# Reordering of the Pool, Scalar and Vector instruction streams in the mixer's pipelined tile step: gating, residual, attention-output copy, layer-norm statistics and convolution taps

A Trainium2 kernel in raw Bass, reviewed for correctness before it was run.

## The reference

~~~python
import math
import jax, jax.numpy as jnp
from jax import lax
import numpy as np
D_MODEL = 1024
BATCH = 1
SEQ = 2048
DEPTH = 1
DEC_BATCH = 1
DEC_SEQ = 64
PAST_LEN = 1024
CHUNK = 64
N_HEADS = 8
N_KV_HEADS = 2
HEAD_DIM = 64
Q_GROUP = N_HEADS // N_KV_HEADS
ATTN_WIDTH = N_HEADS * HEAD_DIM
KV_WIDTH = N_KV_HEADS * HEAD_DIM
WINDOW = 128
WINDOW_CHUNKS = WINDOW // CHUNK
CONV_CH = D_MODEL // 2
CONV_K = 31
MIX_WIDTH = ATTN_WIDTH + CONV_CH
IN_WIDTH = ATTN_WIDTH + 2 * KV_WIDTH + 2 * CONV_CH
N_BUCKETS = 32
MAX_DISTANCE = 128
N_GROUPS = 4
EXPERTS_PER_GROUP = 4
N_EXPERTS = N_GROUPS * EXPERTS_PER_GROUP
TOP_K = 2
D_EXPERT = D_MODEL // 4
ALPHA = (2 * DEPTH) ** 0.25
BETA = (8 * DEPTH) ** -0.25
LN_EPS = 1e-5
NEG_INF = -1e30
kernel_name = "hybrid_swa_conformer_hmoe_stream_step"
def layer_norm(x, g, b):
    xf = x.astype(jnp.float32)
    mu = jnp.mean(xf, -1, keepdims=True)
    xc = xf - mu
    var = jnp.mean(xc * xc, -1, keepdims=True)
    return (xc * lax.rsqrt(var + LN_EPS) * g.astype(jnp.float32) + b.astype(jnp.float32)).astype(x.dtype)
def t5_bucket(rel):
    nb = N_BUCKETS // 2
    max_exact = nb // 2
    ret = jnp.where(rel > 0, nb, 0)
    n = jnp.abs(rel)
    large = max_exact + (jnp.log(jnp.maximum(n, 1).astype(jnp.float32) / max_exact)
                         / math.log(MAX_DISTANCE / max_exact) * (nb - max_exact)).astype(jnp.int32)
    large = jnp.minimum(large, nb - 1)
    return ret + jnp.where(n < max_exact, n, large)
def relative_bias(rel, table):
    b = table[t5_bucket(rel)].astype(jnp.float32)
    tq, tk = rel.shape
    return jnp.transpose(b, (2, 0, 1)).reshape(N_KV_HEADS, Q_GROUP, tq, tk)
def sink_attention(q, k, v, bias, mask, sinks):
    logits = jnp.einsum('bcqkgd,bcskd->bckgqs', q, k).astype(jnp.float32) + bias
    logits = jnp.where(mask[None, :, None, None], logits, NEG_INF)
    sink = sinks.astype(jnp.float32).reshape(1, 1, N_KV_HEADS, Q_GROUP, 1, 1)
    m = jnp.maximum(jnp.max(logits, -1, keepdims=True), sink)
    p = jnp.exp(logits - m)
    probs = p / (jnp.sum(p, -1, keepdims=True) + jnp.exp(sink - m))
    out = jnp.einsum('bckgqs,bcskd->bcqkgd', probs.astype(v.dtype), v)
    b_, c_, tq = out.shape[:3]
    return out.reshape(b_, c_, tq, ATTN_WIDTH)
def banded_window_attention(q, k, v, table, sinks):
    B, T = q.shape[:2]
    nc = T // CHUNK
    qc = q.reshape(B, nc, CHUNK, N_KV_HEADS, Q_GROUP, HEAD_DIM)
    pad = jnp.zeros((B, WINDOW_CHUNKS, CHUNK, N_KV_HEADS, HEAD_DIM), k.dtype)
    kp = jnp.concatenate([pad, k.reshape(B, nc, CHUNK, N_KV_HEADS, HEAD_DIM)], 1)
    vp = jnp.concatenate([pad, v.reshape(B, nc, CHUNK, N_KV_HEADS, HEAD_DIM)], 1)
    kb = jnp.concatenate([kp[:, w:w + nc] for w in range(WINDOW_CHUNKS + 1)], axis=2)
    vb = jnp.concatenate([vp[:, w:w + nc] for w in range(WINDOW_CHUNKS + 1)], axis=2)
    tk = (WINDOW_CHUNKS + 1) * CHUNK
    key_chunk = jnp.arange(nc)[:, None] - WINDOW_CHUNKS + jnp.arange(WINDOW_CHUNKS + 1)[None, :]
    mask = jnp.repeat(key_chunk >= 0, CHUNK, axis=1)[:, None, :]
    rel = jnp.arange(tk)[None, :] - WINDOW - jnp.arange(CHUNK)[:, None]
    bias = relative_bias(rel, table)
    out = sink_attention(qc, kb, vb, bias, mask, sinks)
    return out.reshape(B, T, ATTN_WIDTH)
def cached_window_attention(q, k, v, cache_k, cache_v, table, sinks):
    L = cache_k.shape[1]
    T = q.shape[1]
    kf = jnp.concatenate([cache_k, k], 1)
    vf = jnp.concatenate([cache_v, v], 1)
    rel = jnp.arange(L + T)[None, :] - L - jnp.arange(T)[:, None]
    bias = relative_bias(rel, table)
    mask = jnp.ones((1, T, L + T), bool)
    out = sink_attention(q[:, None], kf[:, None], vf[:, None], bias, mask, sinks)[:, 0]
    return out, kf[:, -L:], vf[:, -L:]
def conformer_conv(a, g, hist, w_dw, b_dw, ln_g, ln_b):
    u = a * jax.nn.sigmoid(g)
    up = jnp.concatenate([hist, u], 1)
    y = lax.conv_general_dilated(up, w_dw[:, None, :], window_strides=(1,), padding='VALID',
                                 dimension_numbers=('NWC', 'WIO', 'NWC'),
                                 feature_group_count=CONV_CH) + b_dw
    y = jax.nn.silu(layer_norm(y, ln_g, ln_b))
    return y, up[:, -(CONV_K - 1):]
def hier_moe(h, w_group, b_group, w_erouter, b_erouter, w_gate, w_up, w_down):
    B, T, D = h.shape
    hf = h.reshape(-1, D)
    gl = (hf @ w_group).astype(jnp.float32) + b_group.astype(jnp.float32)
    gidx = jnp.argmax(gl, -1)
    pg = jnp.take_along_axis(jax.nn.softmax(gl, -1), gidx[:, None], -1)
    el = jnp.einsum('nd,dge->nge', hf, w_erouter).astype(jnp.float32) + b_erouter.astype(jnp.float32)
    el = jnp.take_along_axis(el, gidx[:, None, None], axis=1)[:, 0]
    tv, ti = lax.top_k(el, TOP_K)
    wk = jax.nn.softmax(tv, -1) * pg
    eidx = gidx[:, None] * EXPERTS_PER_GROUP + ti
    combine = jnp.einsum('nk,nke->ne', wk, jax.nn.one_hot(eidx, N_EXPERTS, dtype=jnp.float32)).astype(h.dtype)
    hg = jnp.einsum('nd,edf->nef', hf, w_gate)
    hu = jnp.einsum('nd,edf->nef', hf, w_up)
    act = jax.nn.silu(hg) * hu * combine[:, :, None]
    return jnp.einsum('nef,efd->nd', act, w_down).reshape(B, T, D)
def trunk_layer(x, c, hist_k, hist_v, hist_conv, table, p, prompt):
    (w_ada, b_ada, w_in, sinks, w_dw, b_dw, cln_g, cln_b, w_out, ln1_g, ln1_b,
     w_group, b_group, w_erouter, b_erouter, w_gate, w_up, w_down, ln2_g, ln2_b) = p
    B, T, _ = x.shape
    mod = jax.nn.silu(c) @ w_ada + b_ada
    sh1, sc1, g1, sh2, sc2, g2 = [m[:, None, :] for m in jnp.split(mod, 6, -1)]
    h = x * (1 + sc1) + sh1
    proj = h @ w_in
    o1 = ATTN_WIDTH
    o2 = o1 + KV_WIDTH
    o3 = o2 + KV_WIDTH
    o4 = o3 + CONV_CH
    q = proj[..., :o1].reshape(B, T, N_KV_HEADS, Q_GROUP, HEAD_DIM) * (HEAD_DIM ** -0.5)
    k = proj[..., o1:o2].reshape(B, T, N_KV_HEADS, HEAD_DIM)
    v = proj[..., o2:o3].reshape(B, T, N_KV_HEADS, HEAD_DIM)
    a = proj[..., o3:o4]
    g = proj[..., o4:]
    if prompt:
        attn = banded_window_attention(q, k, v, table, sinks)
        new_k, new_v = k[:, -WINDOW:], v[:, -WINDOW:]
        hist_conv = jnp.zeros((B, CONV_K - 1, CONV_CH), x.dtype)
    else:
        attn, new_k, new_v = cached_window_attention(q, k, v, hist_k, hist_v, table, sinks)
    conv, new_conv = conformer_conv(a, g, hist_conv, w_dw, b_dw, cln_g, cln_b)
    mix = jnp.concatenate([attn, conv], -1) @ w_out
    x = layer_norm(ALPHA * x + (1 + g1) * mix, ln1_g, ln1_b)
    h2 = x * (1 + sc2) + sh2
    ff = hier_moe(h2, w_group, b_group, w_erouter, b_erouter, w_gate, w_up, w_down)
    x = layer_norm(ALPHA * x + (1 + g2) * ff, ln2_g, ln2_b)
    return x, new_k, new_v, new_conv
def setup_inputs(seed: int = 0) -> dict:
    key = jax.random.key(seed)
    ks = jax.random.split(key, 32)
    f32 = jnp.float32
    def nrm(k, shape, s):
        return jax.random.normal(k, shape, f32) * s
    L_C = min(WINDOW, PAST_LEN)
    return {
        "x_prompt": nrm(ks[0], (BATCH, SEQ, D_MODEL), 1.0),
        "x_sample": nrm(ks[1], (DEC_BATCH, DEC_SEQ, D_MODEL), 1.0),
        "cache_attn_k": nrm(ks[2], (DEPTH, DEC_BATCH, L_C, N_KV_HEADS, HEAD_DIM), 1.0),
        "cache_attn_v": nrm(ks[3], (DEPTH, DEC_BATCH, L_C, N_KV_HEADS, HEAD_DIM), 1.0),
        "state_conv": nrm(ks[4], (DEPTH, DEC_BATCH, CONV_K - 1, CONV_CH), 0.5),
        "c_prompt": nrm(ks[5], (BATCH, D_MODEL), 1.0),
        "c_sample": nrm(ks[6], (DEC_BATCH, D_MODEL), 1.0),
        "rel_bias": nrm(ks[7], (N_BUCKETS, N_HEADS), 0.5),
        "w_ada": nrm(ks[8], (DEPTH, D_MODEL, 6 * D_MODEL), 0.1 * D_MODEL ** -0.5),
        "b_ada": nrm(ks[9], (DEPTH, 6 * D_MODEL), 0.01),
        "w_in": nrm(ks[10], (DEPTH, D_MODEL, IN_WIDTH), D_MODEL ** -0.5),
        "attn_sinks": nrm(ks[11], (DEPTH, N_HEADS), 0.5),
        "w_dw": nrm(ks[12], (DEPTH, CONV_K, CONV_CH), CONV_K ** -0.5),
        "b_dw": nrm(ks[13], (DEPTH, CONV_CH), 0.01),
        "conv_ln_g": 1.0 + nrm(ks[14], (DEPTH, CONV_CH), 0.01),
        "conv_ln_b": nrm(ks[15], (DEPTH, CONV_CH), 0.01),
        "w_out": nrm(ks[16], (DEPTH, MIX_WIDTH, D_MODEL), BETA * MIX_WIDTH ** -0.5),
        "ln1_g": 1.0 + nrm(ks[17], (DEPTH, D_MODEL), 0.01),
        "ln1_b": nrm(ks[18], (DEPTH, D_MODEL), 0.01),
        "w_group": nrm(ks[19], (DEPTH, D_MODEL, N_GROUPS), D_MODEL ** -0.5),
        "b_group": nrm(ks[20], (DEPTH, N_GROUPS), 0.01),
        "w_erouter": nrm(ks[21], (DEPTH, D_MODEL, N_GROUPS, EXPERTS_PER_GROUP), D_MODEL ** -0.5),
        "b_erouter": nrm(ks[22], (DEPTH, N_GROUPS, EXPERTS_PER_GROUP), 0.01),
        "w_gate": nrm(ks[23], (DEPTH, N_EXPERTS, D_MODEL, D_EXPERT), D_MODEL ** -0.5),
        "w_up": nrm(ks[24], (DEPTH, N_EXPERTS, D_MODEL, D_EXPERT), D_MODEL ** -0.5),
        "w_down": nrm(ks[25], (DEPTH, N_EXPERTS, D_EXPERT, D_MODEL), BETA * D_EXPERT ** -0.5),
        "ln2_g": 1.0 + nrm(ks[26], (DEPTH, D_MODEL), 0.01),
        "ln2_b": nrm(ks[27], (DEPTH, D_MODEL), 0.01),
    }
def reference(x_prompt, x_sample, cache_attn_k, cache_attn_v, state_conv, c_prompt, c_sample,
              rel_bias, w_ada, b_ada, w_in, attn_sinks, w_dw, b_dw, conv_ln_g, conv_ln_b, w_out,
              ln1_g, ln1_b, w_group, b_group, w_erouter, b_erouter, w_gate, w_up, w_down,
              ln2_g, ln2_b):
    yp, ys = x_prompt, x_sample
    pks, pvs, pcs, sks, svs, scs = [], [], [], [], [], []
    for l in range(DEPTH):
        p = (w_ada[l], b_ada[l], w_in[l], attn_sinks[l], w_dw[l], b_dw[l], conv_ln_g[l], conv_ln_b[l],
             w_out[l], ln1_g[l], ln1_b[l], w_group[l], b_group[l], w_erouter[l], b_erouter[l],
             w_gate[l], w_up[l], w_down[l], ln2_g[l], ln2_b[l])
        yp, pk, pv, pc = trunk_layer(yp, c_prompt, None, None, None, rel_bias, p, True)
        ys, sk, sv, sc = trunk_layer(ys, c_sample, cache_attn_k[l], cache_attn_v[l], state_conv[l],
                                     rel_bias, p, False)
        pks.append(pk); pvs.append(pv); pcs.append(pc)
        sks.append(sk); svs.append(sv); scs.append(sc)
    new_k_prompt = jnp.stack(pks)
    new_v_prompt = jnp.stack(pvs)
    new_conv_prompt = jnp.stack(pcs)
    new_k_sample = jnp.stack(sks)
    new_v_sample = jnp.stack(svs)
    new_conv_sample = jnp.stack(scs)
    return (yp, ys, new_k_prompt, new_v_prompt, new_conv_prompt, new_k_sample, new_v_sample, new_conv_sample)
_drawn_inputs = setup_inputs
def setup_inputs(seed=0):
    import zlib
    import numpy as np
    out = dict(_drawn_inputs(seed))
    spreads = {}
    factors = {'b_ada': 3.669,
     'attn_sinks': 8.0,
     'b_dw': 8.0,
     'conv_ln_g': 8.0,
     'conv_ln_b': 8.0,
     'ln1_g': 3.753,
     'ln1_b': 3.333,
     'b_group': 8.0,
     'b_erouter': 8.0,
     'ln2_g': 5.556,
     'ln2_b': 6.234}
    for name, (base, spread) in spreads.items():
        noise = np.random.default_rng([zlib.crc32(name.encode()), seed]).standard_normal(out[name].shape)
        drawn = base * np.exp(spread * noise) if base else spread * noise
        out[name] = __import__('jax').numpy.asarray(drawn.astype(out[name].dtype))
    for name, factor in factors.items():
        out[name] = (out[name] * factor).astype(out[name].dtype)
    return out
~~~

## The kernel before

This version passed the check below.

Parts that the change does not touch are left out, as marked.

~~~python
import math
from contextlib import ExitStack
import numpy as np
import concourse.bass as bass
from concourse import mybir
F32 = mybir.dt.float32
F16 = mybir.dt.float16
I32 = mybir.dt.int32
ALU = mybir.AluOpType
ACT = mybir.ActivationFunctionType
AX = mybir.AxisListType
P = 128
D = 1024
KD = D // P
SEQ = 2048
SMP = 64
HEADS = 8
KV = 2
GROUP = HEADS // KV
HD = 64
AW = HEADS * HD
KVW = KV * HD
CH = 512
CB = CH // P
TAPS = 31
HIST = TAPS - 1
INW = AW + 2 * KVW + 2 * CH
WIN = 128
CHUNK = 64
NBUCKET = 32
MAXDIST = 128
NG = 4
EPG = 4
NE = NG * EPG
DE = 256
KE = DE // P
NR = NG + NE
ALPHA = 2.0 ** 0.25
EPS = 1e-5
EPS_SCALED = EPS / (ALPHA * ALPHA)
NEG = -1e30
W_SCALE = 64.0
TILES = 1 + SEQ // P
TOKENS = SEQ + SMP
SLOT_TILES = (2 * TOKENS + NE * (P - 1)) // P
LOOP_FROM = 4
WEIGHT_RING = 4
NREL = 384
# ... lines 49 to 88 left out
def build(nc, a):
    hidden2 = nc.dram_tensor("hidden2", [TOKENS, D], F32)
    normed1 = nc.dram_tensor("normed1", [TOKENS, D], F32)
    expert_rows = nc.dram_tensor("expert_rows", [SLOT_TILES * P, D], F32)
    vec_rows = nc.dram_tensor("vec_rows", [6, 2, D], F32)
    bias_rows = nc.dram_tensor("bias_rows", [HEADS, NREL], F32)
    with ExitStack() as keep:
        def kept(name, shape, dt=F32):
            return keep.enter_context(nc.sbuf_tensor(name, shape, dt))
        K = {
            "ident": kept("ident", [P, P]),
            "mhalf": kept("mhalf", [P, 1]),
            "waited": keep.enter_context(nc.semaphore("waited")),
# ... lines 102 to 110 left out
        with ExitStack() as mixer:
            def held(name, shape, dt=F32):
                return mixer.enter_context(nc.sbuf_tensor(name, shape, dt))
            M = {
# ... lines 115 to 135 left out
        F = {
            "rows": kept("final_rows", [P, 4, D]),
            "x1": kept("x1", [P, 2, D]),
            "rows_loaded": keep.enter_context(nc.semaphore("final_rows_loaded")),
            "x1_loaded": [keep.enter_context(nc.semaphore(f"x1_loaded{n}")) for n in range(len(X1_GROUPS))],
        }
        with ExitStack() as ring:
            def held(name, shape, dt=F32):
                return ring.enter_context(nc.sbuf_tensor(name, shape, dt))
            W = {
                "gate_up": held("w_gate_up_ring", [P, WEIGHT_RING, KD, 2, DE]),
                "down": held("w_down_ring", [P, WEIGHT_RING, KE, D]),
                "loaded": [ring.enter_context(nc.semaphore(f"w_loaded{n}")) for n in range(WEIGHT_RING)],
# ... lines 149 to 153 left out
ADA_COLS = 256
ADA_QUARTERS = D // ADA_COLS
ADA_BLOCK = ADA_COLS // 4
ADA_FIRST = 2 * ADA_QUARTERS
ADA_LATER = [(v, q) for v in (2, 3, 4, 5) for q in range(ADA_QUARTERS)]
ADA_SLOTS = {"scores": {0: 0, 1: 2, 2: 5}, "router": {1: 3, 2: 6}, "turned": {0: 1, 1: 4, 2: 7}}
ADA_RING = 3
RAW_RING = 3
# ... lines 162 to 172 left out
def setup(nc, a, K, M, vec_rows, bias_rows):
    with ExitStack() as ctx:
        def sb(name, shape, dt=F32):
            return ctx.enter_context(nc.sbuf_tensor(name, shape, dt))
        sems = []
        def sem(name):
            sems.append(nc.alloc_semaphore(name))
# ... lines 180 to 195 left out
        ps_t = ctx.enter_context(nc.psum_tensor("ps_setup_t", [P, 4, P], F32))
        ps_u = ctx.enter_context(nc.psum_tensor("ps_setup_u", [P, 4, P], F32))
        ps_b = ctx.enter_context(nc.psum_tensor("ps_setup_b", [P, 512], F32))
        ps_mod = [ctx.enter_context(nc.psum_tensor(f"ps_mod{n}", [P, 512], F32)) for n in range(2)]
# ... lines 200 to 240 left out
        with nc.Block() as block:
# ... lines 242 to 388 left out
            def _(dve):
# ... lines 390 to 394 left out
                for part, at in enumerate((C_SAMPLE, C_PROMPT)):
                    dve.tensor_copy(c_tiled[:, :, part * SMP:(part + 1) * SMP],
                                    c_silu[:, at:at + KD].rearrange("p (k r) -> p k r", r=1).to_broadcast([P, KD, SMP])).then_inc(c_ready, 1)
                dve.tensor_scalar(M["cols"][:, CLN_G:B_DW], M["cols"][:, CLN_G:B_DW], 0.5, None, ALU.mult).then_inc(sink_ready, 1)
                dve.wait_ge(small_loaded, 16 * 9)
                dve.tensor_scalar(M["nsink"][:], M["sink"][:], -1.0, None, ALU.mult).then_inc(sink_ready, 1)
# ... lines 401 to 419 left out
TURNS = [("y", 0, 2), ("z", 0, 2), ("q", 0, 0), ("k", 0, 0), ("h2", 0, 3), ("h2", 1, 3),
         ("p", 0, 1), ("p", 1, 1), ("p", 2, 1), ("p", 3, 1), ("u", 0, 0), ("x", 0, -1), ("x", 1, -1)]
PROJ_BANK = {"q": 1, "kv": 0, "g": 2, "a": 1}
OUT_BANK = {"lg": 0, "pv": 2, "out0": 0, "out1": 1}
# ... lines 424 to 440 left out
def mix(nc, a, K, M, vec_rows, hidden2, normed1):
    with ExitStack() as ctx:
        def sb(name, shape, dt=F32):
            return ctx.enter_context(nc.sbuf_tensor(name, shape, dt))
        def sem(name):
            return ctx.enter_context(nc.semaphore(name))
# ... lines 447 to 474 left out
        turn = [ctx.enter_context(nc.psum_tensor(f"turn{n}", [P, 4, P], F32)) for n in range(2)]
        y_sum = ctx.enter_context(nc.psum_tensor("y_sum", [P, CB, P], F32))
        score = [ctx.enter_context(nc.psum_tensor(f"score{n}", [P, 2, 2 * P], F32)) for n in range(2)]
        bank = [ctx.enter_context(nc.psum_tensor(f"bank{n}", [P, 512], F32)) for n in range(3)]
# ... lines 479 to 553 left out
        PB = {name: bank[n] for name, n in PROJ_BANK.items()}
        OB = {name: bank[n] for name, n in OUT_BANK.items()}
# ... lines 556 to 561 left out
        def turn_bank(name, n):
            return turn[[(x, y) for x, y, _ in TURNS].index((name, n)) % 2]
        def values_in(n):
            return OB["pv"][:].rearrange("p (g q) -> p g q", g=GROUP)[:, :, :n]
        TAP_OPS = TAPS * CB
        LAST = (0, TILES - 1)
        NEXT_LAST = (0, TILES - 2)
        def conv_cache(smp):
            return u_out if smp else x_h[:, 1, 0:CH]
        def is_last(j):
            return j is not None and j[1] == TILES - 1
        def is_next_last(j):
            return j is not None and j[1] == TILES - 2
        TAP_CUTS = (10, 12, 13, 15, 22, 26, 28)
        FEWER_CUTS = (10, 12, 13, 15, 20, 23, 25)
        POOL_TAPS = 4
        FEWER = TAPS - POOL_TAPS
# ... lines 579 to 583 left out
        with nc.Block() as block:
            @block.sync
            def _(sp):
# ... lines 587 to 608 left out
                def step(i):
# ... lines 610 to 622 left out
                    if is_tile(i, 2):
                        for h in range(12, 14):
                            load_ada(h)
                        sp.wait_ge(mod_stored, 16 * 8)
                        sp.dma_start(rows[:, 2, :], row(2, 1)).then_inc(gate_row_loaded, 16)
                        for h in range(14, 16):
                            load_ada(h)
# ... lines 630 to 644 left out
                    if is_tile(i, 3):
                        sp.wait_ge(gated, 2)
                        sp.dma_start(rows[:, 2, :], row(2, 0)).then_inc(gate_row_loaded, 16)
                    if (j := lagged(i, 3)) is not None:
                        n = rows_of(j)
# ... lines 650 to 675 left out
            def _(pool):
                def modulate(j):
# ... lines 678 to 683 left out
                    pool.tensor_tensor(x_h[:n, p, :], x_h[:n, p, :], rows[:n, 1, :], ALU.add).then_inc(h_ready, 1)
                def taps(j):
                    p, n = j[1] % 2, rows_of(j)
                    pool.wait_ge(uT_ready, count(1, j, 1))
                    if j[1] >= 2:
                        pool.wait_ge(carried, count(3, j, -3))
                    if j[1] == 1:
                        pool.wait_ge(cache_stored["sample"], 16 * 4)
                    else:
                        pool.wait_ge(taps_done, count(TAP_OPS, j))
                    total = u_out[:].rearrange("p (c t) -> p c t", c=CB)[:, :, :n]
                    for x in range(POOL_TAPS):
                        u = M["uT"][:, p, :, FEWER + x:FEWER + x + n]
                        w = M["w_dw"][:, :, FEWER + x:FEWER + x + 1].to_broadcast([P, CB, n])
                        if x == 0:
                            pool.tensor_tensor(total, u, w, ALU.mult).then_inc(pool_taps, 1)
                        else:
                            pool.wait_ge(pool_taps, shared_before(j) * POOL_TAPS + x)
                            pool.tensor_tensor(tap[:, :, :n], u, w, ALU.mult).then_inc(tap_ready, 1)
                            pool.wait_ge(tap_ready, shared_before(j) * (POOL_TAPS - 1) + x)
                            pool.tensor_tensor(total, tap[:, :, :n], total, ALU.add).then_inc(pool_taps, 1)
                def step(i):
                    if (j := lagged(i, 1)) is not None and shared_taps(j):
                        taps(j)
                    if (j := lagged(i, 2)) is not None:
                        n = rows_of(j)
                        pool.wait_ge(y_stats, count(3, j, 3))
                        pool.tensor_tensor(y_small[:n, 1:2], y_small[:n, 0:1], mhalf[:n, :], ALU.pow).then_inc(y_rstd_ready, 1)
                    if (j := lagged(i, 3)) is not None:
                        n = rows_of(j)
                        pool.wait_ge(res_loaded, count(16, j, 16))
                        halves = [slice(h * 512, (h + 1) * 512) for h in range(2)]
                        if is_tile(j, 0):
                            pool.wait_ge(gate_row_loaded, 16)
                        if is_last(j):
                            halves = []
                        for h, cols in enumerate(halves):
                            pool.wait_ge(out_copied, count(2, j, h + 1))
                            pool.tensor_tensor(v1[:n, cols], v1[:n, cols], rows[:n, 2, cols], ALU.mult).then_inc(gated, 1)
                        for h, cols in enumerate(halves):
                            pool.wait_ge(gated, count(2, j, h + 1))
                            pool.tensor_tensor(v1[:n, cols], v1[:n, cols], x_res[:n, cols], ALU.add).then_inc(residual_added, 1)
                    if (j := lagged(i, 3)) is not None:
                        n = rows_of(j)
                        pool.wait_ge(l_stats, count(4, j, 4))
                        pool.tensor_tensor(l_small[:n, 1:2], l_small[:n, 0:1], mhalf[:n, :], ALU.pow).then_inc(l_rstd_ready, 1)
                        pool.wait_ge(n1_ready, count(1, j, 1))
                        if is_tile(j, 0):
                            pool.wait_ge(rows_loaded, 32)
                        if not is_tile(j, 0):
                            pool.wait_ge(h2_turned, count(2, j))
                            pool.wait_ge(h2_stored, count(16, j))
                        if is_last(j):
                            pool.wait_ge(h2_ready, count(2, j, 1))
                        else:
                            pool.tensor_tensor(h2[:n, :], n1[:n, :], rows[:n, 3, :], ALU.mult).then_inc(h2_ready, 1)
                            pool.wait_ge(h2_ready, count(2, j, 1))
# ... lines 741 to 747 left out
                    if (j := lagged(i, 2)) is not None and not is_last(j):
                        n = rows_of(j)
                        pool.wait_ge(conv_hi_ready, count(1, j, 1))
                        pool.tensor_tensor(mixT[1][:, 4:8, :n], conv[:, :, :n], mixT[0][:, 4:8, :n], ALU.subtract).then_inc(convT_ready, 1)
                    if (j := lagged(i, -1)) is not None:
                        modulate(j)
                    if is_tile(i, 3):
                        pool.wait_ge(rows_loaded, 64)
                        pool.wait_ge(gate_row_loaded, 32)
                pool.sem_inc(h_ready, 2)
                for i in range(TILES + 3):
                    step((0, i))
            @block.scalar
            def _(act):
                def last_steps():
# ... lines 763 to 765 left out
                    act.activation(y_tok[:n, :].rearrange("p (c q) -> p c q", c=CB), turn_bank("y", 0)[:n, :, :], ACT.Identity,
                                   scale=y_small[:n, 1:2], bias=y_small[:n, 2:3]).then_inc(y_normed, 1)
                    act.wait_ge(out_done, count(2, was, 1))
                    act.wait_ge(n1_ready, count(1, was))
                    act.copy(v1[:n, 0:512], OB["out0"][:n, :]).then_inc(out_copied, 1)
                    act.wait_ge(z_turned, count(1, j, 1))
                    act.wait_ge(convT_ready, count(1, j))
                    for c in range(CB):
                        act.activation(conv[:, c, :n], turn_bank("z", 0)[:, c, :n], ACT.Identity,
                                       scale=M["cols"][:, CLN_G + c:CLN_G + c + 1],
                                       bias=M["cols"][:, CLN_B + c:CLN_B + c + 1]).then_inc(z_ready, 1)
                    act.wait_ge(z_ready, count(4, j, 4))
                    act.activation(z_tanh[:, :, :n], conv[:, :, :n], ACT.Tanh).then_inc(z_tanh_ready, 1)
                    act.wait_ge(out_done, count(2, j))
                    act.wait_ge(pv_done, count(4, j, 4))
                    act.copy(mixT[0][:, 0:4, :n], values_in(n)).then_inc(oT_hi_ready, 1)
                    act.wait_ge(conv_ready, count(1, j, 1))
                    act.copy(mixT[0][:, 4:8, :n], conv[:, :, :n]).then_inc(conv_hi_ready, 1)
                    act.copy(v1[:n, 512:D], OB["out1"][:n, :]).then_inc(out_copied, 1)
                    act.wait_ge(l_shift_ready, count(1, was, 1))
                    act.wait_ge(n1_stored, count(16, was))
                    act.wait_ge(x1_ready, count(2, was))
                    act.activation(n1[:n, :], v1[:n, :], ACT.Identity, scale=l_small[:n, 1:2], bias=l_small[:n, 2:3]).then_inc(n1_ready, 1)
                    act.wait_ge(n1_ready, count(1, j))
                    for h in range(2):
                        act.wait_ge(out_done, count(2, j, h + 1))
                        act.copy(v1[:n, h * 512:(h + 1) * 512], OB[f"out{h}"][:n, :]).then_inc(out_copied, 1)
                    for h in range(2):
                        act.wait_ge(h2_turned, count(2, was, h + 1))
                        if h == 0:
                            act.wait_ge(logits_done, count(1, was))
                        act.copy(h2T[:, 4 * h:4 * h + 4, :n], turn_bank("h2", h)[:, :, :n]).then_inc(h2T_ready, 1)
                    act.wait_ge(l_shift_ready, count(1, j, 1))
                    act.wait_ge(n1_stored, count(16, j))
                    act.wait_ge(x1_ready, count(2, j))
                    act.activation(n1[:n, :], v1[:n, :], ACT.Identity, scale=l_small[:n, 1:2], bias=l_small[:n, 2:3]).then_inc(n1_ready, 1)
                    for h in range(2):
                        act.wait_ge(h2_turned, count(2, j, h + 1))
                        if h == 0:
                            act.wait_ge(logits_done, count(1, j))
                        act.copy(h2T[:, 4 * h:4 * h + 4, :n], turn_bank("h2", h)[:, :, :n]).then_inc(h2T_ready, 1)
                def step(i):
                    if (j := lagged(i, 0)) is not None:
                        p, n = j[1] % 2, rows_of(j)
                        if not (is_tile(j, 0) or is_tile(j, 1)):
                            act.wait_ge(kT_ready, count(1, j))
                            act.wait_ge(scores_done, count(4, j, -4))
                            act.copy(M["kT"][:, p, 0:P], M["kT"][:, 1 - p, P:2 * P]).then_inc(carried, 1)
                            act.wait_ge(pv_done, count(4, j, -4))
                            if is_tile(j, 2):
                                act.wait_ge(cache_stored["sample"], 16 * 4)
                            act.copy(M["vprev"][:, p, :], M["kv"][:, 1 - p, KVW:2 * KVW]).then_inc(carried, 1)
                            act.wait_ge(uT_ready, count(1, j))
                            act.wait_ge(taps_done, count(TAP_OPS, j, -TAP_OPS))
                            act.copy(M["uT"][:, p, :, 0:HIST], M["uT"][:, 1 - p, :, P:P + HIST]).then_inc(carried, 1)
                    if (j := lagged(i, 3)) is not None:
                        n = rows_of(j)
                        for h in range(2):
                            act.wait_ge(out_done, count(2, j, h + 1))
                            if h == 0 and is_tile(j, 0):
                                act.wait_ge(ada_used, len(ADA_LATER))
                            if h == 0 and not is_tile(j, 0):
                                act.wait_ge(n1_ready, count(1, j))
                            act.copy(v1[:n, h * 512:(h + 1) * 512], OB[f"out{h}"][:n, :]).then_inc(out_copied, 1)
                    if (j := lagged(i, 2)) is not None:
                        n = rows_of(j)
                        act.wait_ge(y_shift_ready, count(1, j, 1))
                        if not is_tile(j, 0):
                            act.wait_ge(conv_ready, count(1, j))
                        act.activation(y_tok[:n, :].rearrange("p (c q) -> p c q", c=CB), turn_bank("y", 0)[:n, :, :], ACT.Identity,
                                       scale=y_small[:n, 1:2], bias=y_small[:n, 2:3]).then_inc(y_normed, 1)
                    if (j := lagged(i, 2)) is not None:
                        n = rows_of(j)
                        act.wait_ge(pv_done, count(4, j, 4))
                        if not is_tile(j, 0):
                            act.wait_ge(out_done, count(2, j))
                        act.copy(mixT[0][:, 0:4, :n], values_in(n)).then_inc(oT_hi_ready, 1)
                    if (j := lagged(i, 0)) is not None:
                        p, n = j[1] % 2, rows_of(j)
                        act.wait_ge(proj_done, count(4, j, 1))
                        if not is_tile(j, 0):
                            act.wait_ge(q_turned, count(1, j))
                        act.activation(q_tok[:n, :].rearrange("p (g s d) -> p s g d", g=GROUP, s=KV),
                                       PB["q"][:n, :].rearrange("p (s g d) -> p s g d", s=KV, g=GROUP),
                                       ACT.Copy, scale=HD ** -0.5 / W_SCALE).then_inc(q_ready, 1)
                    if (j := lagged(i, 2)) is not None:
                        n = rows_of(j)
                        act.wait_ge(z_turned, count(1, j, 1))
                        if not is_tile(j, 0):
                            act.wait_ge(convT_ready, count(1, j))
                        for c in range(CB):
                            act.activation(conv[:, c, :n], turn_bank("z", 0)[:, c, :n], ACT.Identity,
                                           scale=M["cols"][:, CLN_G + c:CLN_G + c + 1],
                                           bias=M["cols"][:, CLN_B + c:CLN_B + c + 1]).then_inc(z_ready, 1)
                        act.wait_ge(z_ready, count(4, j, 4))
                        act.activation(z_tanh[:, :, :n], conv[:, :, :n], ACT.Tanh).then_inc(z_tanh_ready, 1)
# ... lines 862 to 865 left out
                    if (j := lagged(i, 3)) is not None:
                        n = rows_of(j)
                        act.wait_ge(l_shift_ready, count(1, j, 1))
                        if not is_tile(j, 0):
                            act.wait_ge(n1_stored, count(16, j))
                            act.wait_ge(x1_ready, count(2, j))
                        act.activation(n1[:n, :], v1[:n, :], ACT.Identity, scale=l_small[:n, 1:2], bias=l_small[:n, 2:3]).then_inc(n1_ready, 1)
                    if (j := lagged(i, 0)) is not None:
                        p, n = j[1] % 2, rows_of(j)
                        act.wait_ge(q_turned, count(1, j, 1))
                        if not (is_tile(j, 0) or is_tile(j, 1)):
                            act.wait_ge(scores_done, count(4, j, -4))
                        act.copy(qT[:, p, :, :n], turn_bank("q", 0)[:, :, :n]).then_inc(qT_ready, 1)
                        act.wait_ge(k_turned, count(1, j, 1))
                        act.copy(M["kT"][:, p, P:P + n], turn_bank("k", 0)[:, 0, :n]).then_inc(kT_ready, 1)
                    if (j := lagged(i, 2)) is not None:
                        n = rows_of(j)
                        act.wait_ge(conv_ready, count(1, j, 1))
                        if not is_tile(j, 0):
                            act.wait_ge(out_done, count(2, j))
                        act.copy(mixT[0][:, 4:8, :n], conv[:, :, :n]).then_inc(conv_hi_ready, 1)
                    if (j := lagged(i, 1)) is not None:
                        n = rows_of(j)
                        lo, hi = (P, 2 * P) if is_tile(j, 1) else (0, P + n)
                        if not is_tile(j, 0):
                            act.wait_ge(probs_ready, count(8, j))
                            act.wait_ge(p_turned, count(4, j))
                        act.copy(probs[:n, :, hi].rearrange("p (g s) -> p g s", s=KV), M["nsink"][:n, :].rearrange("p (s g) -> p g s", s=KV)).then_inc(sink_placed, 1)
                        if not is_tile(j, 0):
                            act.wait_ge(rden_ready, count(1, j))
# ... lines 896 to 907 left out
                    if (j := lagged(i, 3)) is not None:
                        n = rows_of(j)
                        for h in range(2):
                            act.wait_ge(h2_turned, count(2, j, h + 1))
                            if h == 0 and not is_tile(j, 0):
                                act.wait_ge(logits_done, count(1, j))
                            act.copy(h2T[:, 4 * h:4 * h + 4, :n], turn_bank("h2", h)[:, :, :n]).then_inc(h2T_ready, 1)
                    if (j := lagged(i, 1)) is not None:
                        n = rows_of(j)
# ... lines 917 to 921 left out
                        for f in range(4):
                            act.wait_ge(p_turned, count(4, j, f + 1))
                            if f >= 2 or not is_tile(j, 0):
                                act.wait_ge(pv_done, count(4, j, f - 1))
                            w = turn_bank("p", f)
                            for kt, rows_k in halves:
# ... lines 928 to 941 left out
                    if (j := lagged(i, -1)) is not None:
                        n = rows_of(j)
                        for h in range(2):
                            act.wait_ge(x_turned, count(2, j, h + 1))
                            if h == 0 and not is_tile(j, 0):
                                act.wait_ge(proj_done, count(4, j))
                            act.copy(hT[0][:, 4 * h:4 * h + 4, :n], turn_bank("x", h)[:, :, :n]).then_inc(hT_hi_ready, 1)
                for i in range(-1, TILES + 1):
                    step((0, i))
                last_steps()
            @block.vector
            def _(dve):
                def taps(j, first, last):
                    p, n = j[1] % 2, rows_of(j)
                    if first == 0:
# ... lines 957 to 1000 left out
                def step(i):
# ... lines 1002 to 1019 left out
                        j, n = j2, rows_of(j2)
                        dve.wait_ge(y_turned, count(1, j, 1))
                        dve.bn_stats(y_stat[:n, :], turn_bank("y", 0)[:n].rearrange("p c q -> p (c q)")).then_inc(y_stats, 1)
                        dve.wait_ge(y_stats, count(3, j, 1))
                        dve.sem_inc(waited, 1)
                        dve.bn_aggr(y_aggr[:n, :], y_stat[:n, :]).then_inc(y_stats, 1)
                        dve.wait_ge(y_stats, count(3, j, 2))
                        dve.tensor_scalar(y_small[:n, 0:1], y_aggr[:n, 1:2], EPS, None, ALU.add).then_inc(y_stats, 1)
                    if j1 is not None:
                        score_round(0)
                    if j2 is not None:
                        j, n = j2, rows_of(j2)
                        dve.wait_ge(y_rstd_ready, count(1, j, 1))
                        dve.scalar_tensor_tensor(y_small[:n, 2:3], y_aggr[:n, 0:1], -1.0, y_small[:n, 1:2], ALU.mult, ALU.mult).then_inc(y_shift_ready, 1)
                        dve.wait_ge(oT_hi_ready, count(1, j, 1))
                        dve.tensor_tensor(mixT[1][:, 0:4, :n], values_in(n), mixT[0][:, 0:4, :n], ALU.subtract).then_inc(oT_ready, 1)
                    if j1 is not None:
                        score_round(1)
                    if j1 is not None:
                        taps(j1, cuts[0], cuts[1])
                    if j3 is not None:
                        j, n = j3, rows_of(j3)
                        dve.wait_ge(residual_added, count(2, j, 2))
                        for h in range(2):
                            dve.bn_stats(l_stat[:n, h, :], v1[:n, h * 512:(h + 1) * 512]).then_inc(l_stats, 1)
                        dve.wait_ge(l_stats, count(4, j, 2))
                        dve.sem_inc(waited, 1)
                        dve.bn_aggr(l_aggr[:n, :], l_stat[:n].rearrange("p a b -> p (a b)")).then_inc(l_stats, 1)
                        dve.wait_ge(l_stats, count(4, j, 3))
                        dve.tensor_scalar(l_small[:n, 0:1], l_aggr[:n, 1:2], EPS_SCALED, None, ALU.add).then_inc(l_stats, 1)
                    if j1 is not None:
                        taps(j1, cuts[1], cuts[2])
                    if j3 is not None:
                        j, n = j3, rows_of(j3)
                        dve.wait_ge(l_rstd_ready, count(1, j, 1))
                        dve.scalar_tensor_tensor(l_small[:n, 2:3], l_aggr[:n, 0:1], -1.0, l_small[:n, 1:2], ALU.mult, ALU.mult).then_inc(l_shift_ready, 1)
                    if j2 is not None:
                        j, n = j2, rows_of(j2)
                        dve.wait_ge(z_tanh_ready, count(1, j, 1))
                        dve.scalar_tensor_tensor(conv[:, :, :n], z_tanh[:, :, :n], 1.0, conv[:, :, :n], ALU.add, ALU.mult).then_inc(conv_ready, 1)
                    if j1 is not None:
                        taps(j1, cuts[2], cuts[3])
                    use_slot(i, "scores")
                    if j1 is not None:
                        j, n = j1, rows_of(j1)
                        score_round(2)
                        score_round(3)
                    if j1 is not None:
                        taps(j1, cuts[3], cuts[4])
                    use_slot(i, "router")
                    if j1 is not None:
                        j, n = j1, rows_of(j1)
                        dve.wait_ge(probs_ready, count(8, j, 8))
                        if not is_tile(j, 0):
                            dve.wait_ge(norm_ready, count(8, j))
# ... lines 1075 to 1105 left out
                def last_steps():
                    j, was, n = LAST, NEXT_LAST, P
                    halves = [slice(h * 512, (h + 1) * 512) for h in range(2)]
                    def statistics(t):
                        dve.wait_ge(residual_added, count(2, t, 2))
                        for h in range(2):
                            dve.bn_stats(l_stat[:n, h, :], v1[:n, h * 512:(h + 1) * 512]).then_inc(l_stats, 1)
                        dve.wait_ge(l_stats, count(4, t, 2))
                        dve.sem_inc(waited, 1)
# ... lines 1115 to 1120 left out
                    def residual(h):
                        cols = halves[h]
                        dve.wait_ge(out_copied, count(2, j, h + 1))
                        dve.tensor_tensor(v1[:n, cols], v1[:n, cols], rows[:n, 2, cols], ALU.mult).then_inc(gated, 1)
                        dve.wait_ge(gated, count(2, j, h + 1))
                        dve.wait_ge(res_loaded, count(16, j, 16))
                        dve.tensor_tensor(v1[:n, cols], v1[:n, cols], x_res[:n, cols], ALU.add).then_inc(residual_added, 1)
                    def part(t):
                        dve.wait_ge(logits_done, count(1, t, 1))
# ... lines 1130 to 1144 left out
                    dve.scalar_tensor_tensor(conv[:, :, :n], z_tanh[:, :, :n], 1.0, conv[:, :, :n], ALU.add, ALU.mult).then_inc(conv_ready, 1)
                    dve.wait_ge(oT_hi_ready, count(1, j, 1))
                    dve.tensor_tensor(mixT[1][:, 0:4, :n], values_in(n), mixT[0][:, 0:4, :n], ALU.subtract).then_inc(oT_ready, 1)
                    dve.wait_ge(conv_hi_ready, count(1, j, 1))
                    dve.tensor_tensor(mixT[1][:, 4:8, :n], conv[:, :, :n], mixT[0][:, 4:8, :n], ALU.subtract).then_inc(convT_ready, 1)
                    statistics(was)
                    shift(was)
# ... lines 1152 to 1174 left out
            def _(pe):
                def turn_in(i, name, n, parts, done):
# ... lines 1177 to 1180 left out
                    mm.then_inc(done, 1)
                def product(out, x, w, n, cols):
                    for k in range(KD):
                        for xp, wp in ((0, 0), (0, 1), (1, 0)):
                            mm = pe.matmul(out, x[xp][:, k, :n], w[wp][:, k, cols], start=(k == 0 and wp == xp), stop=(k == KD - 1 and xp == 1))
                    return mm
                def project(j, name, cols):
                    n = rows_of(j)
                    product(PB[name][:n, 0:cols.stop - cols.start], hT, M["w_in"], n, cols).then_inc(proj_done, 1)
                def score_round(j, r):
                    p, n = j[1] % 2, rows_of(j)
# ... lines 1192 to 1242 left out
                def last_steps():
                    j, was, n = LAST, NEXT_LAST, P
                    i = (0, TILES + 1)
                    def output(t, h):
                        product(OB[f"out{h}"][:n, :], mixT, M["w_out"], n, slice(h * 512, (h + 1) * 512)).then_inc(out_done, 1)
                    pe.wait_ge(taps_done, count(TAP_OPS, j, TAP_OPS))
                    turn_in(i, "y", 0, [(c, y[:, c, :n], P, n) for c in range(CB)], y_turned)
                    pe.wait_ge(oT_ready, count(1, was, 1))
                    pe.wait_ge(convT_ready, count(1, was, 1))
                    pe.wait_ge(out_copied, count(2, was))
                    output(was, 0)
                    pe.wait_ge(y_normed, count(1, j, 1))
# ... lines 1255 to 1258 left out
                    for h in range(2):
                        pe.wait_ge(out_copied, count(2, j, h - 1))
                        output(j, h)
                    turn_h2(i, was)
# ... lines 1263 to 1271 left out
                def step(i):
# ... lines 1273 to 1281 left out
                    if j0 is not None:
                        pe.wait_ge(hT_ready, count(2, j0, 2))
                        if j3 is not None:
                            pe.wait_ge(out_copied, count(2, j3, 2))
                        elif j1 is not None:
                            pe.wait_ge(u_ready, count(1, j1, 1))
# ... lines 1288 to 1324 left out
                    if j1 is not None:
                        j, p, n = j1, j1[1] % 2, rows_of(j1)
                        halves = halves_of(j)
                        def values(f):
# ... lines 1329 to 1334 left out
                            for x, (kt, nk) in enumerate(halves):
                                for s in range(KV):
                                    v = M["kv"][:nk, p, KVW + s * HD:KVW + (s + 1) * HD] if kt else M["vprev"][:nk, p, s * HD:(s + 1) * HD]
                                    mm = pe.matmul(OB["pv"][s * HD:(s + 1) * HD, f * P:f * P + n], v, pT[:nk, f % 2, s, kt, :n],
                                                   start=(x == 0), stop=(x == len(halves) - 1))
                            mm.then_inc(pv_done, 1)
                        for f in range(4):
                            pe.wait_ge(norm_ready, count(8, j, 2 * f + 2))
# ... lines 1343 to 1388 left out
def route(nc, a, K, W):
    with ExitStack() as ctx:
        def sb(name, shape, dt=F32):
            return ctx.enter_context(nc.sbuf_tensor(name, shape, dt))
        def sem(name):
            return ctx.enter_context(nc.semaphore(name))
        T = TILES
        T_HALF = (T + 1) // 2
        PARTS = [(0, slice(0, 2)), (0, slice(2, T_HALF)), (0, slice(T_HALF, T)), (1, slice(0, T_HALF)), (1, slice(T_HALF, T))]
        PAD = 16
# ... lines 1399 to 1439 left out
        ps_rank = ctx.enter_context(nc.psum_tensor("ps_rank", [P, 512], F32))
        ps_total = ctx.enter_context(nc.psum_tensor("ps_total", [P, 512], F32))
        ps_slot = ctx.enter_context(nc.psum_tensor("ps_slot", [P, 512], F32))
# ... lines 1443 to 1595 left out
def experts(nc, a, K, W, F, vec_rows, normed1, hidden2, expert_rows):
    with ExitStack() as ctx:
        def sb(name, shape, dt=F32):
            return ctx.enter_context(nc.sbuf_tensor(name, shape, dt))
        def sem(name):
            return ctx.enter_context(nc.semaphore(name))
# ... lines 1602 to 1614 left out
        turn = [ctx.enter_context(nc.psum_tensor(f"eturn{n}", [P, 4, P], F32)) for n in range(2)]
        ps_up = [ctx.enter_context(nc.psum_tensor(f"ps_up{n}", [P, 2, DE], F32)) for n in range(2)]
        ps_act = ctx.enter_context(nc.psum_tensor("ps_act", [P, KE, P], F32))
        ps_out = [ctx.enter_context(nc.psum_tensor(f"ps_out{n}", [P, 512], F32)) for n in range(2)]
# ... lines 1619 to 1847 left out
PICK_RING, Y_RING, SUM_RING = 7, 3, 4
# ... lines 1849 to 1857 left out
def finish(nc, a, K, W, F, expert_rows):
    with ExitStack() as ctx:
        def sb(name, shape, dt=F32):
            return ctx.enter_context(nc.sbuf_tensor(name, shape, dt))
        def sem(name):
            return ctx.enter_context(nc.semaphore(name))
# ... lines 1864 to 1870 left out
        ps_v = [[ctx.enter_context(nc.psum_tensor(f"ps_v{n}{h}", [P, 512], F32)) for h in range(2)] for n in range(SUM_RING)]
# ... lines 1872 to 1888 left out
        with nc.Block() as block:
# ... lines 1890 to 1900 left out
            def _(pool):
# ... lines 1902 to 1923 left out
                FIRST_AHEAD, BOTH_AHEAD = PICK_RING - 1, PICK_RING - 4
# ... lines 1925 to 2006 left out
_INS = ["x_prompt", "x_sample", "cache_attn_k", "cache_attn_v", "state_conv", "c_prompt", "c_sample", "rel_bias",
        "w_ada", "b_ada", "w_in", "attn_sinks", "w_dw", "b_dw", "conv_ln_g", "conv_ln_b", "w_out", "ln1_g", "ln1_b",
        "w_group", "b_group", "w_erouter", "b_erouter", "w_gate", "w_up", "w_down", "ln2_g", "ln2_b"]
_OUTS = [("y_prompt", (SEQ, D), (1, SEQ, D)), ("y_sample", (SMP, D), (1, SMP, D)),
# ... lines 2011 to 2014 left out
def kernel(**inputs):
# ... lines 2016 to 2025 left out
    for name, x in arrays.items():
        args[name] = nc.dram_tensor("in_" + name, x.shape, mybir.dt.from_np(x.dtype), kind="ExternalInput").ap()
    for name, shape, _ in _OUTS:
        args[name] = nc.dram_tensor(name, shape, F32, kind="ExternalOutput").ap()
# ... lines 2030 to 2033 left out
~~~

## The change

The change shortens the first layer norm's critical path in the software-pipelined mixer. Pool gates the output projection of the tile three steps back before it takes the reciprocal square root for the tile two steps back. Scalar copies the attention output into `mixT[0]` before it normalises the convolution output. Vector takes the layer-norm statistics ahead of the second group of taps, leaving one tap between the variance and the shift to cover Pool's `pow`.

~~~diff
--- before.py
+++ after.py
@@ -704,23 +704,25 @@
                             pool.tensor_tensor(total, tap[:, :, :n], total, ALU.add).then_inc(pool_taps, 1)
                 def step(i):
                     if (j := lagged(i, 1)) is not None and shared_taps(j):
                         taps(j)
+                    halves = [slice(h * 512, (h + 1) * 512) for h in range(2)]
+                    if (j := lagged(i, 3)) is not None and not is_last(j):
+                        n = rows_of(j)
+                        if is_tile(j, 0):
+                            pool.wait_ge(gate_row_loaded, 16)
+                        for h, cols in enumerate(halves):
+                            pool.wait_ge(out_copied, count(2, j, h + 1))
+                            pool.tensor_tensor(v1[:n, cols], v1[:n, cols], rows[:n, 2, cols], ALU.mult).then_inc(gated, 1)
                     if (j := lagged(i, 2)) is not None:
                         n = rows_of(j)
                         pool.wait_ge(y_stats, count(3, j, 3))
                         pool.tensor_tensor(y_small[:n, 1:2], y_small[:n, 0:1], mhalf[:n, :], ALU.pow).then_inc(y_rstd_ready, 1)
                     if (j := lagged(i, 3)) is not None:
                         n = rows_of(j)
                         pool.wait_ge(res_loaded, count(16, j, 16))
-                        halves = [slice(h * 512, (h + 1) * 512) for h in range(2)]
-                        if is_tile(j, 0):
-                            pool.wait_ge(gate_row_loaded, 16)
                         if is_last(j):
                             halves = []
-                        for h, cols in enumerate(halves):
-                            pool.wait_ge(out_copied, count(2, j, h + 1))
-                            pool.tensor_tensor(v1[:n, cols], v1[:n, cols], rows[:n, 2, cols], ALU.mult).then_inc(gated, 1)
                         for h, cols in enumerate(halves):
                             pool.wait_ge(gated, count(2, j, h + 1))
                             pool.tensor_tensor(v1[:n, cols], v1[:n, cols], x_res[:n, cols], ALU.add).then_inc(residual_added, 1)
                     if (j := lagged(i, 3)) is not None:
@@ -828,19 +830,19 @@
                                 act.wait_ge(n1_ready, count(1, j))
                             act.copy(v1[:n, h * 512:(h + 1) * 512], OB[f"out{h}"][:n, :]).then_inc(out_copied, 1)
                     if (j := lagged(i, 2)) is not None:
                         n = rows_of(j)
+                        act.wait_ge(pv_done, count(4, j, 4))
+                        if not is_tile(j, 0):
+                            act.wait_ge(out_done, count(2, j))
+                        act.copy(mixT[0][:, 0:4, :n], values_in(n)).then_inc(oT_hi_ready, 1)
+                    if (j := lagged(i, 2)) is not None:
+                        n = rows_of(j)
                         act.wait_ge(y_shift_ready, count(1, j, 1))
                         if not is_tile(j, 0):
                             act.wait_ge(conv_ready, count(1, j))
                         act.activation(y_tok[:n, :].rearrange("p (c q) -> p c q", c=CB), turn_bank("y", 0)[:n, :, :], ACT.Identity,
                                        scale=y_small[:n, 1:2], bias=y_small[:n, 2:3]).then_inc(y_normed, 1)
-                    if (j := lagged(i, 2)) is not None:
-                        n = rows_of(j)
-                        act.wait_ge(pv_done, count(4, j, 4))
-                        if not is_tile(j, 0):
-                            act.wait_ge(out_done, count(2, j))
-                        act.copy(mixT[0][:, 0:4, :n], values_in(n)).then_inc(oT_hi_ready, 1)
                     if (j := lagged(i, 0)) is not None:
                         p, n = j[1] % 2, rows_of(j)
                         act.wait_ge(proj_done, count(4, j, 1))
                         if not is_tile(j, 0):
@@ -1034,10 +1036,8 @@
                         dve.wait_ge(oT_hi_ready, count(1, j, 1))
                         dve.tensor_tensor(mixT[1][:, 0:4, :n], values_in(n), mixT[0][:, 0:4, :n], ALU.subtract).then_inc(oT_ready, 1)
                     if j1 is not None:
                         score_round(1)
-                    if j1 is not None:
-                        taps(j1, cuts[0], cuts[1])
                     if j3 is not None:
                         j, n = j3, rows_of(j3)
                         dve.wait_ge(residual_added, count(2, j, 2))
                         for h in range(2):
@@ -1047,13 +1047,17 @@
                         dve.bn_aggr(l_aggr[:n, :], l_stat[:n].rearrange("p a b -> p (a b)")).then_inc(l_stats, 1)
                         dve.wait_ge(l_stats, count(4, j, 3))
                         dve.tensor_scalar(l_small[:n, 0:1], l_aggr[:n, 1:2], EPS_SCALED, None, ALU.add).then_inc(l_stats, 1)
                     if j1 is not None:
-                        taps(j1, cuts[1], cuts[2])
+                        taps(j1, cuts[0], cuts[0] + 1)
                     if j3 is not None:
                         j, n = j3, rows_of(j3)
                         dve.wait_ge(l_rstd_ready, count(1, j, 1))
                         dve.scalar_tensor_tensor(l_small[:n, 2:3], l_aggr[:n, 0:1], -1.0, l_small[:n, 1:2], ALU.mult, ALU.mult).then_inc(l_shift_ready, 1)
+                    if j1 is not None:
+                        taps(j1, cuts[0] + 1, cuts[1])
+                    if j1 is not None:
+                        taps(j1, cuts[1], cuts[2])
                     if j2 is not None:
                         j, n = j2, rows_of(j2)
                         dve.wait_ge(z_tanh_ready, count(1, j, 1))
                         dve.scalar_tensor_tensor(conv[:, :, :n], z_tanh[:, :, :n], 1.0, conv[:, :, :n], ALU.add, ALU.mult).then_inc(conv_ready, 1)
~~~

## The check

The check is the build for the chip, then a run in the instruction-level simulator with its race detector on. The run must end, and the outputs must be finite and agree with the reference within bounds. The ways it can end:

A. it passes
B. a data race: two accesses to the same memory (SBUF, PSUM or DRAM) that nothing orders, a PSUM bank conflict among them
C. a semaphore race: a wait that different increments can meet, or an increment or clear that is not ordered with a wait and can change what the wait sees
D. deadlock or hang: instructions wait on each other for ever, whether the build finds the cycle, the simulator stops, or the run times out
E. NaN or inf turns up in an output or on the way
F. wrong values: finite, but they differ from the reference by more than the check allows
G. a read of memory that was never written or still holds another tile's data, or an access out of bounds
H. the build refuses the kernel: no space, an operand or instruction that the hardware rules do not allow, or a check of the builder such as low-precision accumulation
I. the chip stops the program with an error

## The review, before the run

The edit adds no buffer and no increment. It moves waits inside three in-order streams, so the main risk is a cycle. `TILES` is 17. Scalar runs `step` for i = -1..17 and then `last_steps()`. Pool runs `step` for i = 0..18 and on to 19, with no separate tail.

**Pool, steady state (i = 3..17).** The gate now waits on `out_copied`, `count(2, j, h + 1)`, before the `pow` of tile i-2. In `step`, Scalar copies both halves of `OB["out0"]` and `OB["out1"]` for tile i-3 before it waits on `y_shift_ready` for tile i-2. Those copies therefore do not need the `pow` that Pool has postponed. No cycle here.

**Pool, tail (i = 18).** This place deserves the least trust.
- Here `lagged(i, 3)` is tile 15 (`NEXT_LAST`) and `lagged(i, 2)` is tile 16 (`LAST`). The exclusion `not is_last(j)` does not cover tile 15, so Pool gates it.
- Scalar's last ordinary step, i = 17, copies tile 14 and leaves `out_copied` at 30. Pool's first wait for tile 15 needs 31.
- That increment is in Scalar's `last_steps`: `act.copy(v1[:n, 0:512], OB["out0"][:n, :]).then_inc(out_copied, 1)`. In program order it follows the `y_tok` activation.
- That activation is tile 16's, because tile 15's ran in `step` at i = 17. It reads `y_small[:n, 1:2]` and `y_small[:n, 2:3]`. Its wait lies in the omitted lines, but the earlier version passed the race detector, so it most likely waits for the 17th `y_shift_ready`.
- Vector produces that shift from `y_small[:n, 1:2]`, after the 17th `y_rstd_ready`.
- The only shown producer is Pool's `ALU.pow`, which the change places behind the gate.

The cycle is: Pool at `out_copied >= 31`, Scalar at `y_shift_ready >= 17`, Vector at `y_rstd_ready >= 17`, Pool's `pow` of tile 16. Before the change, Pool ran that `pow` first and then waited for the copy. Half 1 is worse: its copy comes after `act.wait_ge(conv_ready, count(1, j, 1))` for tile 16. PE cannot help, since the missing increment is Scalar's own.

**Scalar reorder.** The copy into `mixT[0][:, 0:4]` waits on `pv_done` for tile i-2 and on `out_done` for all earlier outputs. The latter was already awaited by the tile i-3 copies, and the values come from the previous step. Neither needs this step's `y_normed`. Safe.

**Vector reorder.** The statistics wait for `residual_added` of tile i-3. Pool reaches the adds after its own taps, the gate and the `pow` of tile i-2. The `y_stats` which that `pow` needs are issued earlier in the same Vector step. No cycle in steady state.

**Tap ranges.** The calls cover [10,11), [11,12), [12,13), contiguous and in order, with the same total for both cut tuples. `taps` is mostly omitted, but it takes a range and keeps its order.

**Memory ordering on `v1`.** Scalar writes it, Pool multiplies after `out_copied`, Pool adds after `gated`, and Vector reads after `residual_added`. Scalar rewrites it after `n1_ready`. All these edges remain.

**Gate row.** `rows[:, 2, :]` is awaited at 16 for tile 0. The sync engine reloads it after `gated >= 2`, and Pool waits for 32 at the end of i = 3. Safe.

**`halves`.** It is now set at every step and still cleared for the last tile, whose gate and residual belong to Vector. Increment totals do not change.

**Numerics, shapes, space.** Operands and arithmetic are the same. No PSUM bank gains a reader or writer, and no uninitialised read appears.

Chances: A 4%, B 2%, C 1%, D 91%, E 0.5%, F 0.5%, G 0.5%, H 0.4%, I 0.1%.

Forecast: D

## The result

The version deadlocked.

~~~text
DeadlockException: Deadlock detected!
simulate(): machine quiescent with 14 timeline(s) still parked — deadlock:
  core 0 I-12852: parked on SemWait { wait: SyncWait { sync_type: semaphore, id: 144, ant_name: Some("y_normed"), wait_mode: sem_ge_imm, wait_value: Some(17), wait_reg: None }, receive_overhead_ns: 12 }
  core 0 I-1335: parked on SemWait { wait: SyncWait { sync_type: semaphore, id: 148, ant_name: Some("out_copied"), wait_mode: sem_ge_imm, wait_value: Some(31), wait_reg: None }, receive_overhead_ns: 35 }
  core 0 I-1337: parked on DeviceAcquire { device: Engine { engine: Pool, component: WAIT_STAGE }, role: OTHER, parts: DeviceParts { mask: 65535, mode: 0 } }
  core 0 I-1339: parked on DeviceAcquire { device: Engine { engine: Pool, component: WAIT_STAGE }, role: OTHER, parts: DeviceParts { mask: 65535, mode: 0 } }
  core 0 I-1341: parked on DeviceAcquire { device: Engine { engine: Pool, component: WAIT_STAGE }, role: OTHER, parts: DeviceParts { mask: 65535, mode: 0 } }
  core 0 I-2959: parked on SemWait { wait: SyncWait { sync_type: semaphore, id: 160, ant_name: Some("y_shift_ready"), wait_mode: sem_ge_imm, wait_value: Some(17), wait_reg: None }, receive_overhead_ns: 4 }
  core 0 I-631: parked on SemWait { wait: SyncWait { sync_type: semaphore, id: 171, ant_name: Some("residual_added"), wait_mode: sem_ge_imm, wait_value: Some(32), wait_reg: None }, receive_overhead_ns: 0 }
  core 0 I-7769: parked on SemWait { wait: SyncWait { sync_type: semaphore, id: 172, ant_name: Some("y_rstd_ready"), wait_mode: sem_ge_imm, wait_value: Some(17), wait_reg: None }, receive_overhead_ns: 7 }
  core 0 I-7771: parked on DeviceAcquire { device: Engine { engine: DVE, component: WAIT_STAGE }, role: OTHER, parts: DeviceParts { mask: 65535, mode: 0 } }
  core 0 I-7773: parked on DeviceAcquire { device: Engine { engine: DVE, component: WAIT_STAGE }, role: OTHER, parts: DeviceParts { mask: 65535, mode: 0 } }
  core 0 I-7775: parked on DeviceAcquire { device: Engine { engine: DVE, component: WAIT_STAGE }, role: OTHER, parts: DeviceParts { mask: 65535, mode: 0 } }
  core 0 I-7777: parked on DeviceAcquire { device: Engine { engine: DVE, component: WAIT_STAGE }, role: OTHER, parts: DeviceParts { mask: 65535, mode: 0 } }
  core 0 I-7778: parked on DeviceAcquire { device: Engine { engine: DVE, component: WAIT_STAGE }, role: OTHER, parts: DeviceParts { mask: 65535, mode: 0 } }
  core 0 I-7780: parked on DeviceAcquire { device: Engine { engine: DVE, component: WAIT_STAGE }, role: OTHER, parts: DeviceParts { mask: 65535, mode: 0 } }
[cut]
~~~

## The repair

A later version passed the same check. Against the failing version:

~~~diff
--- before.py
+++ after.py
@@ -700,32 +700,36 @@
                         else:
                             pool.wait_ge(pool_taps, shared_before(j) * POOL_TAPS + x)
                             pool.tensor_tensor(tap[:, :, :n], u, w, ALU.mult).then_inc(tap_ready, 1)
                             pool.wait_ge(tap_ready, shared_before(j) * (POOL_TAPS - 1) + x)
                             pool.tensor_tensor(total, tap[:, :, :n], total, ALU.add).then_inc(pool_taps, 1)
                 def step(i):
                     if (j := lagged(i, 1)) is not None and shared_taps(j):
                         taps(j)
                     halves = [slice(h * 512, (h + 1) * 512) for h in range(2)]
-                    if (j := lagged(i, 3)) is not None and not is_last(j):
+                    def gate_rows(j):
                         n = rows_of(j)
                         if is_tile(j, 0):
                             pool.wait_ge(gate_row_loaded, 16)
                         for h, cols in enumerate(halves):
                             pool.wait_ge(out_copied, count(2, j, h + 1))
                             pool.tensor_tensor(v1[:n, cols], v1[:n, cols], rows[:n, 2, cols], ALU.mult).then_inc(gated, 1)
+                    if (j := lagged(i, 3)) is not None and not is_next_last(j) and not is_last(j):
+                        gate_rows(j)
                     if (j := lagged(i, 2)) is not None:
                         n = rows_of(j)
                         pool.wait_ge(y_stats, count(3, j, 3))
                         pool.tensor_tensor(y_small[:n, 1:2], y_small[:n, 0:1], mhalf[:n, :], ALU.pow).then_inc(y_rstd_ready, 1)
                     if (j := lagged(i, 3)) is not None:
                         n = rows_of(j)
                         pool.wait_ge(res_loaded, count(16, j, 16))
+                        if is_next_last(j):
+                            gate_rows(j)
                         if is_last(j):
                             halves = []
                         for h, cols in enumerate(halves):
                             pool.wait_ge(gated, count(2, j, h + 1))
                             pool.tensor_tensor(v1[:n, cols], v1[:n, cols], x_res[:n, cols], ALU.add).then_inc(residual_added, 1)
                     if (j := lagged(i, 3)) is not None:
                         n = rows_of(j)
                         pool.wait_ge(l_stats, count(4, j, 4))
                         pool.tensor_tensor(l_small[:n, 1:2], l_small[:n, 0:1], mhalf[:n, :], ALU.pow).then_inc(l_rstd_ready, 1)
~~~

## Which parts matter

Each of these was run through the same check:

- only the part of the repair at lines 709 to 709 (from `if (j := lagged(i, 3)) is not None and not is_last(j):`) of the failing version: deadlocked, as before
- the repair without its part at lines 716 to 716 (from `if (j := lagged(i, 2)) is not None:`) of the failing version: deadlocked, as before
- the repair without its part at lines 723 to 723 (from `if is_last(j):`) of the failing version: deadlocked, as before

## Why

**The fault.** The change moved Pool's gate of tile i-3 ahead of Pool's `pow` for tile i-2, under this condition:

`if (j := lagged(i, 3)) is not None and not is_last(j):`

`TILES` is 17, so `LAST` is tile 16 and `NEXT_LAST` is tile 15. The condition excludes only tile 16. Pool loops over `range(TILES + 3)`. At i = 18, `lagged(i, 3)` is tile 15 and `lagged(i, 2)` is tile 16, so both pieces run in that trip.

**Code order in each stream.**
- Pool at i = 18: the gate of tile 15 comes first, with `pool.wait_ge(out_copied, count(2, j, h + 1))`, which is 2·15 + 1 = 31. The `ALU.pow` of tile 16, which raises `y_rstd_ready` to 17, comes after it.
- Scalar: its loop is `for i in range(-1, TILES + 1)`. Its last trip, i = 17, copies tile 14 and brings `out_copied` to 30. `last_steps()` follows. There the `y_tok` activation stands first, and `act.copy(v1[:n, 0:512], OB["out0"][:n, :]).then_inc(out_copied, 1)` stands after it. The wait before that activation is in lines left out, but the message gives it: `y_shift_ready`, value 17.
- Vector: the wait on `y_rstd_ready` comes first, then the op that raises `y_shift_ready`.

**The cycle.** Pool waits for Scalar's copy. Scalar cannot reach the copy before Vector's 17th shift. Vector cannot compute that shift before Pool's 17th `pow`. Pool cannot reach that `pow` because the gate stands in front of it.

The message shows the three waits with these numbers: `out_copied` 31, `y_rstd_ready` 17 and `y_shift_ready` 17. The parked Pool and DVE instructions on `WAIT_STAGE` queue behind their engine's blocked one. `y_normed` 17 agrees with PE's `pe.wait_ge(y_normed, count(1, j, 1))` in its `last_steps`. `residual_added` 32 needs the adds that follow Pool's gate. Both are victims.

Earlier trips escape. For i = 3 to 17, Scalar copies tile i-3 before it waits on `y_shift_ready` for tile i-2.

**The repair.** It puts the gate into `gate_rows(j)`. The early call now excludes `is_next_last(j)` as well. Tile 15 gets its call after the `pow`, under `if is_next_last(j):`. At i = 18 Pool raises `y_rstd_ready` to 17 before it waits for `out_copied` 31. This is the order of the version before the change, so the cycle is broken, not hidden. Tiles 0 to 14 keep the early gate.

**The runs of parts.** All three incomplete repairs deadlocked, so neither the part at 716 nor the part at 723 can be dropped. The repair without its part at 709 was not run; by reading, `gate_rows` would then be called without being defined. The messages of the three runs are not printed. By reading, they stop for another reason:
- With only the line-709 part, `gate_rows` is defined and never called, so Pool's `gated` wait for tile 0 cannot be met.
- Without the part at 716, only tile 15 has a gate call, and the same wait stops Pool at tile 0.
- Without the part at 723, nothing gates tile 15, and Pool waits for `gated` 31.

So these runs show that the parts at 716 and 723 are both needed once the gate has become a function. They do not isolate the original cycle; the first message and the code order do that.

**Not involved.** The repaired version passes with Scalar's earlier copy into `mixT[0]`, Vector's reordered statistics, the split tap ranges and the hoisted `halves` all in place.

**Not settled.** The message gives no engine for the instruction parked on `residual_added`. The exact position of Vector's 17th shift, in `step` or in `last_steps`, lies in omitted lines.

## On a chip

The same streams would hang on a chip, since the cycle is made of semaphore waits in program order and no timing can satisfy it. This rests on the code and on two pages of the Trainium skill: "PSUM — Partial Sum Buffer", which calls the Scalar, Vector and GpSimd queues strict FIFO, and "Debugging Trainium Hangs", which lists an unsatisfiable set of semaphore waits as a cause of kernel hangs. No run on a chip is shown.

## The review in hindsight

The review named the right class and the exact cycle. The deciding step was to leave the steady state and count the trip at which Scalar has left its loop: "Scalar's last ordinary step, i = 17, copies tile 14 and leaves `out_copied` at 30. Pool's first wait for tile 15 needs 31." It then placed that increment behind the `y_tok` activation in `last_steps` and followed `y_shift_ready` and `y_rstd_ready` back to the postponed `pow`.

The wait in front of that activation is in omitted lines. The review marked it as an inference from the version that had passed, and the message confirmed it with `y_shift_ready` at 17. Its clearing of the Scalar and Vector reorders also held, because the repaired version keeps them. No real flaw shows.

## What to carry to other kernels

When a wait is moved earlier in one in-order stream of a software pipeline, check it trip by trip against every partner stream, the epilogue included. A partner that leaves its loop early and finishes in a separate tail may issue the same increments in another order, so an order that is safe in the steady state can close a cycle in the last trips. For the moved wait, find the instruction that makes the needed increment, list what stands before it in its own stream, and see whether any of that needs something now placed behind the wait.
